# A change to a kernel

A Trainium2 kernel in raw Bass. Each change is traced through the code before it is run; then its result is given, and at the end why.

## The inputs

From the reference program:

~~~python
D_MODEL = 1024
BATCH = 1
SEQ = 256
DEPTH = 2
GLA_HEADS = 4
GLA_DK = 64
GLA_DV = 128
GLA_KEY = GLA_HEADS * GLA_DK
GLA_VAL = GLA_HEADS * GLA_DV
GATE_RANK = 16
GATE_NORMALIZER = 16.0
CHUNK = 64
CONV_CH = 512
CONV_WIDTH = 31
MIX_WIDTH = GLA_VAL + CONV_CH
IN_COLS = 2 * GLA_KEY + 2 * GLA_VAL + GATE_RANK + 2 * CONV_CH
D_FF = 2816
N_EXPERTS = 8
TOP_K = 2
N_DENSE = (DEPTH + 1) // 2
N_MOE = DEPTH // 2
EPS = 1e-6
kernel_name = "hybrid_gla_conformer_moe_trunk"
_drawn_inputs = setup_inputs
def setup_inputs(seed: int = 0) -> dict:
    key = jax.random.key(seed)
    ks = jax.random.split(key, 24)
    f32 = jnp.float32
    nrm = lambda k, s, sc: jax.random.normal(k, s, f32) * sc
    D = D_MODEL
    return {
        "x": jax.random.normal(ks[0], (BATCH, SEQ, D), f32),
        "ln1_w": 1.0 + nrm(ks[1], (DEPTH, D), 0.02),
        "w_in": nrm(ks[2], (DEPTH, D, IN_COLS), D ** -0.5),
        "w_gate_up": nrm(ks[3], (DEPTH, GATE_RANK, GLA_KEY), GATE_RANK ** -0.5),
        "b_gate": nrm(ks[4], (DEPTH, GLA_KEY), 0.1),
        "gla_norm_w": 1.0 + nrm(ks[5], (DEPTH, GLA_DV), 0.02),
        "conv_w": nrm(ks[6], (DEPTH, CONV_WIDTH, CONV_CH), CONV_WIDTH ** -0.5),
        "conv_b": nrm(ks[7], (DEPTH, CONV_CH), 0.02),
        "cn_w": 1.0 + nrm(ks[8], (DEPTH, CONV_CH), 0.02),
        "cn_b": nrm(ks[9], (DEPTH, CONV_CH), 0.02),
        "w_out": nrm(ks[10], (DEPTH, MIX_WIDTH, D), MIX_WIDTH ** -0.5),
        "ln2_w": 1.0 + nrm(ks[11], (DEPTH, D), 0.02),
        "wd_gate": nrm(ks[12], (N_DENSE, D, D_FF), D ** -0.5),
        "wd_up": nrm(ks[13], (N_DENSE, D, D_FF), D ** -0.5),
        "wd_down": nrm(ks[14], (N_DENSE, D_FF, D), D_FF ** -0.5),
        "w_router": nrm(ks[15], (N_MOE, D, N_EXPERTS), D ** -0.5),
        "we_gate": nrm(ks[16], (N_MOE, N_EXPERTS, D, D_FF), D ** -0.5),
        "we_up": nrm(ks[17], (N_MOE, N_EXPERTS, D, D_FF), D ** -0.5),
        "we_down": nrm(ks[18], (N_MOE, N_EXPERTS, D_FF, D), D_FF ** -0.5),
        "final_norm_w": 1.0 + nrm(ks[19], (D,), 0.02),
    }
def setup_inputs(seed=0):
    import zlib
    import numpy as np
    out = dict(_drawn_inputs(seed))
    spreads = {}
    factors = {}
    for name, (base, spread) in spreads.items():
        noise = np.random.default_rng([zlib.crc32(name.encode()), seed]).standard_normal(out[name].shape)
        drawn = base * np.exp(spread * noise) if base else spread * noise
        out[name] = __import__('jax').numpy.asarray(drawn.astype(out[name].dtype))
    for name, factor in factors.items():
        out[name] = (out[name] * factor).astype(out[name].dtype)
    return out
~~~

## The kernel

This version passes the check below. Parts that the changes do not touch are left out, as marked.

~~~python
from contextlib import ExitStack
import concourse.bass as bass
from concourse import mybir
F32 = mybir.dt.float32
F32R = mybir.dt.float32r
I32 = mybir.dt.int32
U8 = mybir.dt.uint8
ALU = mybir.AluOpType
ACT = mybir.ActivationFunctionType
AX = mybir.AxisListType.X
P = 128
UNIT = 2048
# ... lines 13 to 17 left out
def trunk(nc, x, ln1_w, w_in, w_gate_up, b_gate, gla_norm_w, conv_w, conv_b, cn_w, cn_b, w_out,
          ln2_w, wd_gate, wd_up, wd_down, w_router, we_gate, we_up, we_down, final_norm_w, out):
    _, T, D = x.shape
    L, _, IN_COLS = w_in.shape
    RANK, KEY = w_gate_up.shape[1:]
    DV = gla_norm_w.shape[1]
    TAPS, CH = conv_w.shape[1:]
# ... lines 25 to 27 left out
    FF = wd_gate.shape[2]
    NE = w_router.shape[2]
    TT, KD, CT, KT = T // P, D // P, CH // P, KEY // P
    HALF = D // 2
# ... lines 32 to 35 left out
    IN_AT = {"Q": 0, "K": KEY, "CA0": OFF_CA, "CB0": OFF_CB, "CA1": OFF_CA + 256, "CB1": OFF_CB + 256,
# ... lines 37 to 41 left out
    N_MIX = N_IN + N_OUT
    CHUNKS = FF // 256
    N_FF = 3 * CHUNKS
    BASE = [0, N_MIX + N_FF]
    DENSE0 = N_MIX
    MOE0 = BASE[1] + N_MIX
# ... lines 48 to 55 left out
    EC = FF // 512 + 1
    plan = []
    for c in range(EC):
        parts = 2 if c < EC - 1 else 1
# ... lines 60 to 72 left out
    ITEMS = NE + EXTRA
    DIAGS = 6
    ctx = ExitStack()
    with ctx:
        def sem(name):
            return ctx.enter_context(nc.semaphore(name))
        def on(stack):
            return lambda name, shape, dt=F32: stack.enter_context(nc.sbuf_tensor(name, shape, dt))
        sb = on(ctx)
# ... lines 82 to 86 left out
        X = sb("X", [P, TT, D])
        t_hi = sb("t_hi", [P, KD, T], F32R)
        t_lo = sb("t_lo", [P, KD, T], F32R)
        lnw = sb("lnw", [P, D])
        ident = sb("ident", [P, P])
        ones = sb("ones", [P, P])
        masks = sb("masks", [P, 8, P], U8)
        taps = sb("taps", [P, L, TAPS, CT])
        NPV = KT + 3 * CT + 1
        pv = sb("pv", [P, L, NPV])
# ... lines 97 to 103 stand in the diff
        slot_of = sb("slot_of", [P, ITEMS + 1, TT])
        gate_of = sb("gate_of", [P, ITEMS + 1, TT])
# ... lines 106 to 112 left out
        pv_rows = sc("pv_rows", [P, P])
        gr_raw = sc("gr_raw", [P, L, KD, RANK])
        rt_raw = sc("rt_raw", [P, KD, NE])
# ... lines 116 to 127 left out
        Difs = sm("Difs", [P, 2, KT, T])
        cum = sm("cum", [P, KT, T])
        att = sm("att", [P, 2, 2 * TT, P])
# ... lines 131 to 136 left out
        c_rms = cum[:, 0, :]
        gr_t = Difs[0:RANK, 1, 0, :]
# ... lines 139 to 144 stand in the diff
        dg = sd("dg", [P, 512])
        dact = sd("dact", [P, 512])
# ... lines 147 to 152 left out
        xg = se("xg", [P, D])
        xs_hi, y_hi = (t_hi[:].rearrange("p a b -> p (a b)")[:, D * k:D * (k + 1)] for k in range(2))
        xs_lo, y_lo = (t_lo[:].rearrange("p a b -> p (a b)")[:, D * k:D * (k + 1)] for k in range(2))
        xs_hi, xs_lo = (a.rearrange("p (k j) -> p k j", j=P) for a in (xs_hi, xs_lo))
        eg = se("eg", [P, 512])
        eact = se("eact", [P, 512])
        eT_hi = se("eT_hi", [P, 4, P], F32R)
        eT_lo = se("eT_lo", [P, 4, P], F32R)
        sel = se("sel", [P, TT, P])
        selT = se("selT", [P, T], F32R)
        cur = se("cur", [P, TT])
        mark = se("mark", [P, TT, 2])
        slot_gate = se("slot_gate", [P, 1])
# ... lines 166 to 169 left out
        rout = se("rout", [P, 24, TT, NE])
        before = se("before", [P, P])
        slot_no = se("slot_no", [P, P])
        s4.close()
        YB = ctx.enter_context(nc.psum_tensor("YB", [P, 4, 512], F32))
        WBS = ctx.enter_context(nc.psum_tensor("WBS", [P, 4, 512], F32))
        WB = [WBS[:, i, :] for i in range(4)]
        raw_ready = [sem(f"raw_ready{i}") for i in range(RAW)]
        x_ready = [sem(f"x_ready{t}") for t in range(TT)]
        first_lnw_ready = sem("first_lnw_ready")
        rows_ready, lnw_ready = sem("rows_ready"), sem("lnw_ready")
# ... lines 181 to 191 stand in the diff
        conv_step = [sem(f"conv_step{c}") for c in range(CT)]
        gate_abs, gate_exp, gate_ln, gate_min, gate_sub, cum_ready = (sem(s) for s in ("gate_abs", "gate_exp", "gate_ln", "gate_min", "gate_sub", "cum_ready"))
        qk_ready, v_ready = sem("qk_ready"), sem("v_ready")
        dif_ready, decay_ready, qE_ready, kE_ready, level_done, level_read = (sem(s) for s in (
            "dif_ready", "decay_ready", "qE_ready", "kE_ready", "level_done", "level_read"))
        coarse_read = sem("coarse_read")
        o_done, o_squared, o_summed, o_rooted, o_inverted, og_ready, o_gated, o_turned, mix_hi, mix_lo = (sem(s) for s in (
            "o_done", "o_squared", "o_summed", "o_rooted", "o_inverted", "og_ready", "o_gated", "o_turned", "mix_hi", "mix_lo"))
# ... lines 200 to 206 stand in the diff
        cur_ready, sel_ready, gathered, xs_hi_ready, xs_lo_ready = (sem(s) for s in (
            "cur_ready", "sel_ready", "gathered", "xs_hi_ready", "xs_lo_ready"))
        picked_ready = sem("picked_ready")
        egate_ready, eact_ready, eT_done, eT_hi_ready, eT_lo_ready = (sem(s) for s in (
            "egate_ready", "eact_ready", "eT_done", "eT_hi_ready", "eT_lo_ready"))
        y_hi_ready, y_lo_ready, scattered, quad_added, selT_done, selT_ready = (sem(s) for s in (
# ... lines 213 to 221 left out
        PV_BG, PV_CB, PV_CW, PV_CBB, PV_GN = 0, KT, KT + CT, KT + 2 * CT, KT + 3 * CT
# ... lines 223 to 225 left out
        for w in range(max(TAPS - EARLY, BY_VECTOR)):
            DVE_CONV += [(c, w + EARLY) for c in (0, 1) if w + EARLY < TAPS] + [(2, w)] * (w < BY_VECTOR)
# ... lines 228 to 238 stand in the diff
            return n % RAW, n // RAW + 1
# ... lines 240 to 247 left out
        def _(sp):
# ... lines 249 to 258 left out
            def load(n, src, k):
                slot, _ = slot_use(n)
                if n >= RAW:
                    sp.wait_ge(unit_used, used(n - RAW))
                sp.dma_start(raw[slot][:].rearrange("p (k c) -> p k c", k=k), src).then_inc(raw_ready[slot], 16)
            def load_mixer(l):
                for j, name in enumerate(ORDER[l]):
                    c0 = IN_AT[name]
                    load(BASE[l] + j, w_in[l, :, c0:c0 + 256].rearrange("(k p) c -> p k c", p=P), 8)
# ... lines 268 to 273 stand in the diff
                    load(BASE[l] + N_IN + i, w_out[l, 256 * j:256 * (j + 1), :].rearrange("(k p) n -> p k n", p=P), 2)
# ... lines 275 to 302 left out
            sp.wait_ge(meta_ready, 1)
            last = sp.value_load(meta[0:1, 0:1], min_val=NE - 1, max_val=ITEMS - 1)
            with sp.If(last > NE - 1):
                with sp.Fori(NE - 1, last) as k:
# ... lines 307 to 313 stand in the diff
        @block.gpsimd
        def _(pool):
            steps = [0]
            def step(ins):
                steps[0] += 1
                ins.then_inc(pool_step, 1)
                pool.wait_ge(pool_step, steps[0])
# ... lines 321 to 367 left out
            for t in range(TT):
# ... lines 369 to 381 stand in the diff
                    fetch_rows(k + 1)
        @block.scalar
        def _(act):
            def hi(n, item=None):
# ... lines 386 to 390 left out
                else:
                    act.wait_ge(raw_ready[slot], item * (16 * N_FF // RAW) + 16 * use)
                    act.wait_ge(unit_used, item * N_FF + (n - MOE_RING + 1))
                act.activation(w_hi[:, hi_slot(n), :], raw[slot][:], ACT.Copy).then_inc(hi_ready, 1)
            preloads = []
# ... lines 396 to 403 stand in the diff
                for g in range(2):
                    q = 2 * t + g
                    act.wait_ge(h_turned, 4 * j + q + 1)
                    act.activation(t_hi[:, 4 * g:4 * g + 4, P * t:P * (t + 1)], turn_bank(j, q).rearrange("p (k t) -> p k t", k=4),
                                   ACT.Copy).then_inc(t_hi_ready, 1)
            def seam(j):
                preload(ACT.Sqrt)
                for t in range(TT):
                    act.wait_ge(added, TT * (j - 1) + t + 1)
                    square(j, t)
                    turned(j, t)
            def after_unit(n):
                act.wait_ge(unit_used, used(n))
# ... lines 417 to 547 left out
            turned(0, 1)
# ... lines 549 to 555 stand in the diff
            mixer(0)
# ... lines 557 to 584 left out
            while done < N_FF + 4:
                hi(d0 + done)
# ... lines 587 to 593 stand in the diff
            for g in range(2):
                act.wait_ge(gathered, g + 1)
                act.activation(xs_hi[:, 4 * g:4 * g + 4, :], YB[:, 2 + g, :].rearrange("p (k j) -> p k j", k=4), ACT.Copy).then_inc(
# ... lines 597 to 601 left out
            def y_part():
                act.activation(y_hi, YB[:, 0:2, :].rearrange("p a c -> p (a c)"), ACT.Copy, scale=slot_gate[:]).then_inc(y_hi_ready, 1)
# ... lines 604 to 632 left out
            act.wait_ge(meta_ready, 1)
            last = act.value_load(meta[0:1, 0:1], min_val=NE - 1, max_val=ITEMS - 1)
            with act.If(last > NE - 1):
# ... lines 636 to 647 stand in the diff
                slot, _ = slot_use(n)
# ... lines 649 to 653 left out
            def normalize(j, t):
                m = TT * j + t + 1
                dve.wait_ge(rooted, m)
                dve.reciprocal(rstd[:, t:t + 1], rstd[:, t:t + 1]).then_inc(inverted, 1)
                dve.wait_ge(inverted, m)
                if t == 0:
                    dve.wait_ge(lnw_ready if j else first_lnw_ready, 16 * max(j, 1))
                dve.scalar_tensor_tensor(out=h[:, t, :], in0=X[:, t, :], scalar=rstd[:, t:t + 1], in1=lnw[:],
                                         op0=ALU.mult, op1=ALU.mult).then_inc(normed, 1)
            def turned(j, t):
                for g in range(2):
                    q = 2 * t + g
                    dst = (slice(None), slice(4 * g, 4 * g + 4), slice(P * t, P * (t + 1)))
                    dve.wait_ge(t_hi_ready, 4 * j + q + 1)
                    dve.tensor_tensor(t_lo[dst], turn_bank(j, q).rearrange("p (k t) -> p k t", k=4), t_hi[dst].bitcast(F32),
                                      ALU.subtract).then_inc(t_lo_ready, 1)
            def residual(t):
                dve.tensor_tensor(X[:, t, :], X[:, t, :], YB[:, 2 * t:2 * t + 2, :].rearrange("p a c -> p (a c)"),
                                  ALU.add).then_inc(added, 1)
            def seam(j, n):
                dve.wait_ge(tile_done, j)
                residual(0)
                normalize(j, 0)
                turned(j, 0)
                after_unit(n)
                residual(1)
                normalize(j, 1)
                turned(j, 1)
            def after_unit(n):
                dve.wait_ge(unit_used, used(n))
            def mixer(l):
# ... lines 685 to 727 left out
                def level_read_out(n):
# ... lines 729 to 733 left out
                    for r in range(2):
                        bank = YB[:, 2 * (n % 2) + r, :]
                        ins = dve.copy_predicated(att[:, r], masks[:, n - 1:n, :].broadcast_to([P, 2 * TT, P]),
                                                  bank.rearrange("p (a i) -> p a i", i=P))
# ... lines 738 to 750 stand in the diff
                lo(b + 5)
# ... lines 752 to 847 left out
                for j in range(2):
                    chans = slice(HEADS + 2 * j, HEADS + 2 * j + 2)
                    dve.wait_ge(c_hi, 2 * l + j + 1)
                    dve.tensor_tensor(t_lo[:, chans, :], c_sq.rearrange("p (c t) -> p c t", c=CT)[:, 2 * j:2 * j + 2, :],
                                      t_hi[:, chans, :].bitcast(F32), ALU.subtract).then_inc(c_lo, 1)
                lo(b + N_MIX + 1)
            normalize(0, 0)
            turned(0, 0)
# ... lines 856 to 865 stand in the diff
            seam(1, DENSE0 - 1)
# ... lines 867 to 889 left out
            while done < N_FF + 4:
                lo(d0 + done)
# ... lines 892 to 904 stand in the diff
            wide = (P, TT, NE)
# ... lines 906 to 908 left out
            for e in range(NE):
# ... lines 910 to 918 stand in the diff
                step(dve.tensor_tensor(score, eq, prefer, ALU.mult))
                step(dve.tensor_reduce(top[:, :, 2 + k], score, AX, ALU.max))
                step(dve.tensor_tensor(onehot, score, each(top[:, :, 2 + k:3 + k]), ALU.is_equal))
# ... lines 922 to 929 stand in the diff
            step(dve.tensor_tensor(lead[:, :, 4], lead[:, :, 3], lead[:, :, 1], ALU.mult))
# ... lines 931 to 940 stand in the diff
                dve.wait_ge(cur_ready, count)
                for t in range(TT):
                    ins = dve.tensor_scalar(sel[:, t, :], slot_no[:], cur[:, t:t + 1], None, ALU.is_equal)
                ins.then_inc(sel_ready, 1)
            def take_picked(bank):
                dve.tensor_copy(picked[:], bank[:, 0:2]).then_inc(picked_ready, 1)
            def turn_rows(count):
# ... lines 948 to 961 stand in the diff
            prod = rout[:, 17:20].rearrange("p k t e -> p t k e")
# ... lines 963 to 971 left out
            step(dve.tensor_reduce(top[:, 0, 4:4 + EXTRA], prod[:, 0], AX, ALU.add))
# ... lines 973 to 1003 stand in the diff
                for u in range(N_FF):
# ... lines 1005 to 1038 left out
            last = dve.value_load(meta[0:1, 0:1], min_val=NE - 1, max_val=ITEMS - 1)
            with dve.If(last > NE - 1):
# ... lines 1041 to 1051 stand in the diff
                if item is None:
                    pe.wait_ge(hi_ready, n + 1)
                    pe.wait_ge(lo_ready, n + 1)
                else:
                    pe.wait_ge(hi_ready, item * N_FF + (n + 1))
                    pe.wait_ge(lo_ready, item * N_FF + (n + 1))
                return w_hi[:, hi_slot(n), :], w_lo[n % RAW][:]
            def channels_unit(n, bank, between=None):
                hi, lo = (w.rearrange("p (k c) -> p k c", k=KD) for w in unit(n))
# ... lines 1061 to 1093 left out
            def down_half(n, a_hi, a_lo, k0, t, first=False, last=False, between=None):
                hi, lo = (w.rearrange("p (k c) -> p k c", k=2) for w in unit(n))
                tok = slice(P * t, P * (t + 1))
                for k in range(2):
                    if k and between is not None:
                        between()
                    for a, w, s, e in ((a_hi, hi, True, False), (a_hi, lo, False, False), (a_lo, hi, False, True)):
                        for half in range(2):
                            ins = pe.matmul(YB[:, 2 * t + half, :], a[:, k0 + k, tok], w[:, k, HALF * half:HALF * (half + 1)],
                                            start=(first and k == 0 and s), stop=(last and k == 1 and e))
                if t == TT - 1:
                    ins.then_inc(unit_used, 1)
                elif last:
                    ins.then_inc(tile_done, 1)
# ... lines 1108 to 1119 left out
            def last_two(j, n, parts):
                for i, (a_hi, a_lo, k0) in enumerate(parts):
                    if j == 2:
                        pe.wait_ge(dT_hi_ready, CHUNKS - 1 + i)
                        pe.wait_ge(dT_lo_ready, CHUNKS - 1 + i)
                    else:
# ... lines 1126 to 1133 stand in the diff
                    q = 2 * t + g
                    if q == 2 and j:
                        pe.wait_ge(t_lo_ready, 4 * j + 2)
                    for k in range(4):
                        ins = pe.transpose(turn_bank(j, q)[:, P * k:P * (k + 1)], h[:, t, P * (4 * g + k):P * (4 * g + k + 1)], ident[:])
                    ins.then_inc(h_turned, 1)
            def turned(j, q):
                pe.wait_ge(t_hi_ready, 4 * j + q + 1)
                pe.wait_ge(t_lo_ready, 4 * j + q + 1)
            def mixer(l):
# ... lines 1144 to 1164 left out
                def level(n):
# ... lines 1166 to 1179 left out
                    for place, hp, js, is_ in pairs:
                        for r in range(2):
                            rows = slice(DK * r, DK * (r + 1))
                            bank = YB[:, 2 * (n % 2) + r, :]
# ... lines 1184 to 1189 left out
                tokens_tile("V0", 0, 2 * l)
                if l:
# ... lines 1192 to 1199 stand in the diff
                    tokens_tile("V0", 1)
                channels("CA0", between=gate_logits)
# ... lines 1202 to 1265 left out
                ins.then_inc(c_varied, 1)
# ... lines 1267 to 1277 stand in the diff
            tokens_half(n, WB[0], 0, 1)
# ... lines 1279 to 1283 left out
            for c in range(1, CHUNKS):
# ... lines 1285 to 1297 left out
                if c < CHUNKS - 1:
                    pe.wait_ge(dT_hi_ready, c)
                    pe.wait_ge(dT_lo_ready, c)
                    down_unit(n, dT_hi[:, (c - 1) % 2], dT_lo[:, (c - 1) % 2], 0, c == 1)
# ... lines 1302 to 1325 stand in the diff
                    for t in range(TT):
                        ins = pe.matmul(bank[:, P * k:P * (k + 1)], h[:, t, cs], sel[:, t, :], start=(t == 0), stop=(t == TT - 1))
                ins.then_inc(gathered, 1)
            def scatter(r, bank):
                t, half = divmod(r, 2)
                cs = slice(HALF * half, HALF * (half + 1))
                tok = slice(P * t, P * (t + 1))
                pe.matmul(bank, selT[:, tok], y_hi[:, cs], start=True, stop=False)
                pe.matmul(bank, selT[:, tok], y_lo[:, cs], start=False, stop=True).then_inc(scattered, 1)
            def pick(bank):
                for t in range(TT):
                    ins = pe.matmul(bank[:, 0:2], sel[:, t, :], mark[:, t, :], start=(t == 0), stop=(t == TT - 1))
# ... lines 1338 to 1351 stand in the diff
                        k0 = 4 * part
                        hi, lo = (w.rearrange("p (k c) -> p k c", k=nk) for w in (hi, lo))
                        bank = WB[(0 if what == "gate" else 2) + c % 2][:, 0:width]
# ... lines 1355 to 1359 left out
                    else:
                        if part == 0:
# ... lines 1362 to 1370 stand in the diff
                                                    start=(first and s), stop=(last and e))
                    ins.then_inc(unit_used, 1)
# ... lines 1373 to 1400 left out
            last = pe.value_load(meta[0:1, 0:1], min_val=NE - 1, max_val=ITEMS - 1)
# ... lines 1402 to 1411 stand in the diff
    import numpy as np
# ... lines 1413 to 1424 left out
~~~

## The check

Each version is built for the chip and then run in the instruction-level simulator with its race detector on. The run must end, and the outputs must be finite and agree with the reference within bounds. A version can fail by a data race, a semaphore race, a deadlock, NaN or inf, wrong values, a read of memory that it has not written, or a refusal by the build. The simulator fills memory that was never written with NaN and refuses most reads of bytes that still belong to an earlier tile.

## Change 1, to the kernel above

~~~diff
--- before.py
+++ after.py
@@ -97,7 +97,7 @@
         gr_hi = sb("gr_hi", [P, L, KD, RANK], F32R)
         gr_lo = sb("gr_lo", [P, L, KD, RANK], F32R)
         wgu = sb("wgu", [RANK, L, KEY])
-        rt = sb("rt", [P, KD, 2 * NE], F32R)
+        rt = sb("rt", [P, KD, NE])
         eps = sb("eps", [P, 1])
         ss = sb("ss", [P, TT])
         rstd = sb("rstd", [P, TT])
@@ -139,6 +139,7 @@
         cgate = acc[:, 2:4, :]
         diag = sm("diag", [P, DIAGS, P])
         o_ss = sm("o_ss", [P, TT * HEADS])
+        xT = [Difs[:].rearrange("p a k t -> p (a k t)"), att[:].rearrange("p r a i -> p (r a i)")]
         s2.close()
         s3 = ExitStack()
         sd = on(s3)
@@ -181,11 +182,12 @@
         small_ready = sem("small_ready")
         hi_ready, lo_ready, unit_used = sem("hi_ready"), sem("lo_ready"), sem("unit_used")
         pool_step, consts_ready, turned_rows, params_ready = sem("pool_step"), sem("consts_ready"), sem("turned_rows"), sem("params_ready")
-        small_hi, small_lo = sem("small_hi"), sem("small_lo")
+        small_hi, small_lo, router_ready = sem("small_hi"), sem("small_lo"), sem("router_ready")
         squared, rooted, inverted, normed = sem("squared"), sem("rooted"), sem("inverted"), sem("normed")
         h_turned, t_hi_ready, t_lo_ready = sem("h_turned"), sem("t_hi_ready"), sem("t_lo_ready")
         tile_done = sem("tile_done")
         added = sem("added")
+        half_done, half_added, x_turned, xT_ready = sem("half_done"), sem("half_added"), sem("x_turned"), sem("xT_ready")
         gr_done, gr_copied, logit_done = (sem(s) for s in ("gr_done", "gr_copied", "logit_done"))
         cgate_ready, cu_ready, pads_ready = (sem(s) for s in ("cgate_ready", "cu_ready", "pads_ready"))
         diag_ready, diag_used = sem("diag_ready"), sem("diag_used")
@@ -200,7 +202,8 @@
         c_summed, c_centred, c_squared, c_varied, c_rooted, c_inverted, c_scaled, c_silu, c_hi, c_lo = (sem(s) for s in (
             "c_summed", "c_centred", "c_squared", "c_varied", "c_rooted", "c_inverted", "c_scaled", "c_silu", "c_hi", "c_lo"))
         dgate_ready, dact_ready, dT_hi_ready, dT_lo_ready = (sem(s) for s in ("dgate_ready", "dact_ready", "dT_hi_ready", "dT_lo_ready"))
-        counts_done, xs_half_ready = sem("counts_done"), sem("xs_half_ready")
+        counts_done, xs_half_ready, xs_lo_half_ready = sem("counts_done"), sem("xs_half_ready"), sem("xs_lo_half_ready")
+        y_half_done, end_hi, end_lo, end_scaled, end_root = (sem(s) for s in ("y_half_done", "end_hi", "end_lo", "end_scaled", "end_root"))
         d_turned = sem("d_turned")
         logits_done, route_step, lead_exp, choice_ready, places_done, meta_ready, lead_ready = (sem(s) for s in (
             "logits_done", "route_step", "lead_exp", "choice_ready", "places_done", "meta_ready", "lead_ready"))
@@ -228,11 +231,11 @@
         PE_CONV = [(3, w) for w in range(TAPS)] + [(2, w) for w in range(BY_VECTOR, TAPS)]
         STEPS = [TAPS, TAPS, BY_VECTOR + 1, 1]
         IN_BANK = {"V0": 0, "V1": 3, "CA0": 1, "CB0": 2, "CA1": 1, "CB1": 2, "G0": 0, "G1": 1}
-        TURN_BANKS = [[0, 1, 1, 2], [0, 1, 1, 3]]
+        TURN_BANKS = [[0, 1, 1, 2], [0, 1, 1, 3], [0, 1, 1, 2], [0, 1, 2, 3]]
         def in_bank(name):
             return YB[:, 2 + "QK".index(name), :] if name in "QK" else WB[IN_BANK[name]]
         def turn_bank(j, q):
-            return WB[TURN_BANKS[j == 1][q]]
+            return WB[TURN_BANKS[j][q]]
         def o_banks(k):
             return WBS[:, k:k + 2, :].rearrange("p a c -> p (a c)")
         def slot_use(n):
@@ -268,6 +271,7 @@
                     if l == 0 and j == 0:
                         for layer in range(L):
                             small(layer)
+                        sp.dma_start(pv_rows[L * NPV:L * NPV + KD, :], ln2_w[1].rearrange("(k p) -> k p", p=P)).then_inc(rows_ready, 16)
                         sp.dma_start(wgu[:], w_gate_up.rearrange("l r c -> r l c")).then_inc(small_ready, 16)
                         sp.dma_start(rt_raw[:], w_router[0].rearrange("(k p) e -> p k e", p=P)).then_inc(small_ready, 16)
                 for i, j in enumerate([0, 1, 2, 3]):
@@ -307,7 +311,7 @@
                     e = sp.value_load(meta[0:1, bass.ds(k - (NE - 2), 1)], min_val=0, max_val=NE - 1)
                     load_expert(e, k + 1)
             for t in range(TT):
-                sp.wait_ge(normed, 4 * TT + t + 1)
+                sp.wait_ge(normed, 4 * TT + [1, 3][t])
                 sp.dma_start(out[0, P * t:P * (t + 1), :], h[:, t, :]).then_inc(out_stored, 16)
             sp.wait_ge(out_stored, 16 * TT)
         norm_weights = [ln1_w[0], ln2_w[0], ln1_w[1], ln2_w[1], final_norm_w]
@@ -369,13 +373,13 @@
                 pool.wait_ge(normed, 3 * TT + t + 1)
                 pool.dma_start(h_rows[P * t:P * (t + 1), :], h[:, t, :]).then_inc(h_stored, 16)
             pool.wait_ge(h_stored, 16 * TT)
-            pool.wait_ge(meta_ready, 1)
             def fetch_rows(i):
                 pool.wait_ge(rows_ready_at, i + 1)
                 pool.sem_inc(rows_taken, 1)
                 pool.indirect_dma_start(xg[:], None, h_rows[:, :], bass.IndirectOffsetOnAxis(rows_at[:, 0:1], 0)).then_inc(xg_ready, 16)
             for i in range(NE):
                 fetch_rows(i)
+            pool.wait_ge(meta_ready, 1)
             last = pool.value_load(meta[0:1, 0:1], min_val=NE - 1, max_val=ITEMS - 1)
             with pool.If(last > NE - 1):
                 with pool.Fori(NE - 1, last) as k:
@@ -396,8 +400,8 @@
             def preload(func):
                 act.activation(idle[:, len(preloads):len(preloads) + 1], eps[:], func)
                 preloads.append(func)
-            def square(j, t):
-                act.activation(h[:, t, :], X[:, t, :], ACT.Square, accum_out=ss[:, t:t + 1]).then_inc(squared, 1)
+            def square(j, t, unread=None):
+                act.activation(h[:, t, :] if unread is None else unread, X[:, t, :], ACT.Square, accum_out=ss[:, t:t + 1]).then_inc(squared, 1)
                 act.wait_ge(squared, TT * j + t + 1)
                 act.activation(rstd[:, t:t + 1], ss[:, t:t + 1], ACT.Sqrt, scale=1.0 / D, bias=eps[:]).then_inc(rooted, 1)
             def turned(j, t):
@@ -549,7 +553,6 @@
             act.wait_ge(small_ready, 16 * (L + 2))
             for l in range(L):
                 act.activation(gr_hi[:, l], gr_raw[:, l], ACT.Copy).then_inc(small_hi, 1)
-            act.activation(rt[:, :, 0:NE], rt_raw[:], ACT.Copy).then_inc(small_hi, 1)
             hi(1)
             hi(2)
             hi(3)
@@ -587,7 +590,10 @@
                 done += 1
             seam(2)
             mixer(1)
-            seam(3)
+            preload(ACT.Sqrt)
+            for t in range(TT):
+                act.wait_ge(added, TT * 2 + t + 1)
+                square(3, t)
             preload(ACT.Exp)
             act.wait_ge(lead_ready, 1)
             act.activation(rout[:, 12, :, 1], rout[:, 12, :, 0], ACT.Exp).then_inc(lead_exp, 1)
@@ -636,12 +642,19 @@
                 with act.Fori(NE - 1, last) as k:
                     next_two(k)
                     expert(k + 1, k)
-            act.wait_ge(unit_used, (last + 1) * N_FF + MOE0)
-            y_part()
+            for half in range(2):
+                if half:
+                    act.wait_ge(unit_used, (last + 1) * N_FF + MOE0)
+                else:
+                    act.wait_ge(y_half_done, last + 1)
+                act.activation(y_hi[:, HALF * half:HALF * (half + 1)], YB[:, half, :], ACT.Copy, scale=slot_gate[:]).then_inc(end_hi, 1)
             preload(ACT.Sqrt)
             for t in range(TT):
                 act.wait_ge(quad_added, last * 4 + 3 + 2 * t)
-                square(4, t)
+                square(4, t, [h[:, 0, :], xg[:]][t])
+            act.wait_ge(end_scaled, 1)
+            act.wait_ge(inverted, 5 * TT)
+            act.activation(h[:, 1, HALF:], h[:, 1, HALF:], ACT.Copy, scale=rstd[:, 1:2]).then_inc(normed, 1)
         @block.vector
         def _(dve):
             def lo(n, item=None):
@@ -738,13 +751,20 @@
                         ins.then_inc(level_read, 1)
                 if l:
                     lo(b + 4)
+                if l == 0:
+                    dve.wait_ge(turned_rows, L + 1)
+                    dve.tensor_copy(taps[:].rearrange("p l w c -> p (l w c)"), YB[:, 2, 0:L * TAPS * CT])
+                    ln_at = L * (TAPS * CT + NPV)
+                    dve.wait_ge(small_ready, 16 * (L + 2))
+                    dve.tensor_tensor(rt[:], rt_raw[:], YB[:, 2, ln_at:ln_at + KD].unsqueeze(2).broadcast_to([P, KD, NE]),
+                                      ALU.mult).then_inc(router_ready, 1)
+                    dve.tensor_copy(pv[:].rearrange("p l c -> p (l c)"),
+                                    YB[:, 2, L * TAPS * CT:L * (TAPS * CT + NPV)]).then_inc(params_ready, 1)
+                if l == 0:
+                    dve.wait_ge(router_ready, 1)
                 dve.wait_ge(gr_done, l + 1)
                 dve.tensor_copy(gr_t, YB[0:RANK, 0, 0:T]).then_inc(gr_copied, 1)
                 if l == 0:
-                    dve.wait_ge(turned_rows, L + 1)
-                    dve.tensor_copy(taps[:].rearrange("p l w c -> p (l w c)"), YB[:, 2, 0:L * TAPS * CT])
-                    dve.tensor_copy(pv[:].rearrange("p l c -> p (l c)"),
-                                    YB[:, 2, L * TAPS * CT:L * (TAPS * CT + NPV)]).then_inc(params_ready, 1)
                     lo(b + 2)
                     lo(b + 3)
                     lo(b + 4)
@@ -856,10 +876,9 @@
             normalize(0, 1)
             lo(0)
             turned(0, 1)
-            dve.wait_ge(small_hi, 3)
+            dve.wait_ge(small_hi, L)
             for l in range(L):
                 dve.tensor_tensor(gr_lo[:, l], gr_raw[:, l], gr_hi[:, l].bitcast(F32), ALU.subtract).then_inc(small_lo, 1)
-            dve.tensor_tensor(rt[:, :, NE:], rt_raw[:], rt[:, :, 0:NE].bitcast(F32), ALU.subtract).then_inc(small_lo, 1)
             lo(1)
             mixer(0)
             d0 = DENSE0
@@ -892,13 +911,30 @@
                 done += 1
             seam(2, BASE[1] - 1)
             mixer(1)
-            seam(3, MOE0 - 1)
+            def x_turn(q):
+                dve.wait_ge(x_turned, q + 1)
+                dve.tensor_copy(xT[q // 2][:, HALF * (q % 2):HALF * (q % 2 + 1)], turn_bank(3, q)).then_inc(xT_ready, 1)
+            dve.wait_ge(tile_done, 3)
+            residual(0)
+            x_turn(0)
+            x_turn(1)
+            normalize(3, 0)
+            for half in range(2):
+                if half:
+                    after_unit(MOE0 - 1)
+                else:
+                    dve.wait_ge(half_done, 1)
+                part = X[:, 1, HALF * half:HALF * (half + 1)]
+                dve.tensor_tensor(part, part, YB[:, 2 + half, :], ALU.add).then_inc([half_added, added][half], 1)
+            x_turn(2)
+            x_turn(3)
+            normalize(3, 1)
             steps = [0]
             def step(ins):
                 steps[0] += 1
                 ins.then_inc(route_step, 1)
                 dve.wait_ge(route_step, steps[0])
-            lg, eq, score, first, l2, second, comb, chosen, place, over, rank = (rout[:, k] for k in range(11))
+            eq, score, first, l2, second, comb, chosen, place, over, rank = (rout[:, k] for k in range(1, 11))
             lead = rout[:, 12]
             top = rout[:, 13]
             prefer = rout[:, 14]
@@ -910,9 +946,7 @@
                 ins = dve.memset(prefer[:, :, e:e + 1], float(NE - e))
             step(ins)
             dve.wait_ge(logits_done, 1)
-            parts = YB[:, 0, 0:TT * 2 * NE].rearrange("p (t a e) -> p t a e", t=TT, a=2)
-            step(dve.tensor_copy(lg, parts[:, :, 0, :]))
-            step(dve.tensor_tensor(lg, lg, parts[:, :, 1, :], ALU.add))
+            lg = YB[:, 0, 0:TT * NE].rearrange("p (t e) -> p t e", t=TT)
             def largest(values, k, onehot):
                 step(dve.tensor_reduce(top[:, :, k], values, AX, ALU.max))
                 step(dve.tensor_tensor(eq, values, each(top[:, :, k:k + 1]), ALU.is_equal))
@@ -922,8 +956,16 @@
             largest(lg, 0, first)
             step(dve.scalar_tensor_tensor(out=l2, in0=first, scalar=NEG, in1=lg, op0=ALU.mult, op1=ALU.add))
             largest(l2, 1, second)
-            dve.tensor_tensor(lead[:, :, 0], top[:, :, 1], top[:, :, 0], ALU.subtract).then_inc(lead_ready, 1)
             dve.tensor_tensor(chosen, first, second, ALU.add).then_inc(choice_ready, 1)
+            step(dve.tensor_tensor(lead[:, :, 5], top[:, :, 1], top[:, :, 0], ALU.subtract))
+            dve.tensor_tensor(lead[:, :, 0], lead[:, :, 5], rstd[:], ALU.mult).then_inc(lead_ready, 1)
+            dve.wait_ge(places_done, 1)
+            step(dve.scalar_tensor_tensor(out=place, in0=YB[:, 1, 0:TT * NE].rearrange("p (t e) -> p t e", t=TT), scalar=1.0,
+                                          in1=chosen, op0=ALU.add, op1=ALU.mult))
+            step(dve.tensor_scalar(place, place, -1.0, None, ALU.add))
+            for t in range(TT):
+                ins = dve.tensor_scalar(sel[:, t, :], slot_no[:], place[:, t, 0:1], None, ALU.is_equal)
+            ins.then_inc(sel_ready, 1)
             dve.wait_ge(lead_exp, 1)
             step(dve.tensor_scalar(lead[:, :, 2], lead[:, :, 1], 1.0, None, ALU.add))
             step(dve.reciprocal(lead[:, :, 3], lead[:, :, 2]))
@@ -931,10 +973,7 @@
             step(dve.tensor_tensor(first, first, each(lead[:, :, 3:4]), ALU.mult))
             step(dve.tensor_tensor(second, second, each(lead[:, :, 4:5]), ALU.mult))
             step(dve.tensor_tensor(comb, first, second, ALU.add))
-            dve.wait_ge(places_done, 1)
-            step(dve.scalar_tensor_tensor(out=place, in0=YB[:, 1, 0:TT * NE].rearrange("p (t e) -> p t e", t=TT), scalar=1.0,
-                                          in1=chosen, op0=ALU.add, op1=ALU.mult))
-            step(dve.tensor_scalar(place, place, -1.0, None, ALU.add))
+            dve.tensor_copy(mark[:, :, 1], comb[:, :, 0]).then_inc(cur_ready, 1)
             def select(item, count):
                 dve.tensor_copy(cur[:], slot_of[:, bass.ds(item, 1), :].rearrange("p o t -> p (o t)"))
                 dve.tensor_copy(mark[:, :, 1], gate_of[:, bass.ds(item, 1), :].rearrange("p o t -> p (o t)")).then_inc(cur_ready, 1)
@@ -948,14 +987,33 @@
                 dve.wait_ge(picked_ready, count)
                 dve.tensor_scalar(selT[:], token_row[:], picked[:, 0:1], None, ALU.is_equal)
                 dve.tensor_copy(slot_gate[:], picked[:, 1:2]).then_inc(selT_ready, 1)
-            for t in range(TT):
-                ins = dve.tensor_scalar(sel[:, t, :], slot_no[:], place[:, t, 0:1], None, ALU.is_equal)
-            ins.then_inc(sel_ready, 1)
-            dve.tensor_copy(mark[:, :, 1], comb[:, :, 0]).then_inc(cur_ready, 1)
             step(dve.tensor_copy(slot_of[:, 0:NE, :].rearrange("p e t -> p t e"), place))
             step(dve.tensor_copy(gate_of[:, 0:NE, :].rearrange("p e t -> p t e"), comb))
+            def y_part(count):
+                dve.wait_ge(y_hi_ready, count)
+                dve.scalar_tensor_tensor(out=y_lo, in0=YB[:, 0:2, :].rearrange("p a c -> p (a c)"), scalar=slot_gate[:],
+                                         in1=y_hi.bitcast(F32), op0=ALU.mult, op1=ALU.subtract).then_inc(y_lo_ready, 1)
+            def xs_part(count):
+                for g, ready in enumerate((xs_half_ready, xs_hi_ready)):
+                    half = slice(4 * g, 4 * g + 4)
+                    dve.wait_ge(ready, count)
+                    dve.tensor_tensor(xs_lo[:, half, :], WB[2 * g].rearrange("p (k j) -> p k j", k=4),
+                                      xs_hi[:, half, :].bitcast(F32), ALU.subtract).then_inc([xs_lo_half_ready, xs_lo_ready][g], 1)
+            def add_quad(r, count, bank):
+                t, half = divmod(r, 2)
+                dve.wait_ge(scattered, count)
+                dve.wait_ge(quad_added, count)
+                dst = X[:, t, HALF * half:HALF * (half + 1)]
+                dve.tensor_tensor(dst, dst, bank, ALU.add).then_inc(quad_added, 1)
+            for g, ready in enumerate((xs_half_ready, xs_hi_ready)):
+                half = slice(4 * g, 4 * g + 4)
+                dve.wait_ge(ready, 1)
+                dve.tensor_tensor(xs_lo[:, half, :], YB[:, 2 + g, :].rearrange("p (k j) -> p k j", k=4),
+                                  xs_hi[:, half, :].bitcast(F32), ALU.subtract).then_inc([xs_lo_half_ready, xs_lo_ready][g], 1)
+            dve.wait_ge(selT_done, 1)
+            take_picked(WB[1])
             dve.wait_ge(counts_done, 1)
-            step(dve.tensor_scalar(over[:, 0, :], YB[:, 3, 0:NE], float(P), None, ALU.is_gt))
+            step(dve.tensor_scalar(over[:, 0, :], WB[2][:, 0:NE], float(P), None, ALU.is_gt))
             step(dve.tensor_tensor_scan(rank[:, 0, :], ones[:, 0:NE], over[:, 0, :], 0.0, ALU.mult, ALU.add))
             shape3 = [P, EXTRA, NE]
             pick = rout[:, 15:17].rearrange("p a t e -> p (a t) e")[:, 0:EXTRA, :]
@@ -973,31 +1031,6 @@
             step(dve.tensor_scalar(top[:, 0, 4:4 + EXTRA], top[:, 0, 4:4 + EXTRA], -1.0, float(NE), ALU.mult, ALU.add))
             step(dve.tensor_scalar(meta[:, 1:1 + EXTRA], top[:, 0, 4:4 + EXTRA], float(NE - 1), None, ALU.min))
             dve.tensor_scalar(meta[:, 0:1], rank[:, 0:1, NE - 1], float(NE - 1), None, ALU.add).then_inc(meta_ready, 1)
-            def y_part(count):
-                dve.wait_ge(y_hi_ready, count)
-                dve.scalar_tensor_tensor(out=y_lo, in0=YB[:, 0:2, :].rearrange("p a c -> p (a c)"), scalar=slot_gate[:],
-                                         in1=y_hi.bitcast(F32), op0=ALU.mult, op1=ALU.subtract).then_inc(y_lo_ready, 1)
-            def xs_part(count):
-                for g, ready in enumerate((xs_half_ready, xs_hi_ready)):
-                    half = slice(4 * g, 4 * g + 4)
-                    dve.wait_ge(ready, count)
-                    ins = dve.tensor_tensor(xs_lo[:, half, :], WB[2 * g].rearrange("p (k j) -> p k j", k=4),
-                                            xs_hi[:, half, :].bitcast(F32), ALU.subtract)
-                ins.then_inc(xs_lo_ready, 1)
-            def add_quad(r, count, bank):
-                t, half = divmod(r, 2)
-                dve.wait_ge(scattered, count)
-                dve.wait_ge(quad_added, count)
-                dst = X[:, t, HALF * half:HALF * (half + 1)]
-                dve.tensor_tensor(dst, dst, bank, ALU.add).then_inc(quad_added, 1)
-            for g, ready in enumerate((xs_half_ready, xs_hi_ready)):
-                half = slice(4 * g, 4 * g + 4)
-                dve.wait_ge(ready, 1)
-                ins = dve.tensor_tensor(xs_lo[:, half, :], YB[:, 2 + g, :].rearrange("p (k j) -> p k j", k=4),
-                                        xs_hi[:, half, :].bitcast(F32), ALU.subtract)
-            ins.then_inc(xs_lo_ready, 1)
-            dve.wait_ge(selT_done, 1)
-            take_picked(WB[1])
             dve.memset(started[:, 0:1], 0.0).then_inc(eact_ready, 1)
             dve.memset(started[:, 1:2], 0.0).then_inc(quad_added, 1)
             def expert(i, prev):
@@ -1041,11 +1074,23 @@
                 with dve.Fori(NE - 1, last) as k:
                     next_two(k)
                     expert(k + 1, k)
-            y_part(last + 1)
-            for r in range(4):
-                add_quad(r, last * 4 + (r + 1), WB[r])
-            for t in range(TT):
-                normalize(4, t)
+            for half in range(2):
+                cols = slice(HALF * half, HALF * (half + 1))
+                dve.wait_ge(end_hi, half + 1)
+                dve.scalar_tensor_tensor(out=y_lo[:, cols], in0=YB[:, half, :], scalar=slot_gate[:], in1=y_hi[:, cols].bitcast(F32),
+                                         op0=ALU.mult, op1=ALU.subtract).then_inc(end_lo, 1)
+            for n, r in enumerate((0, 1, 2, 3)):
+                t, half = divmod(r, 2)
+                dve.wait_ge(scattered, last * 4 + (n + 1 if n in (0, 3) else 3))
+                dst = X[:, t, HALF * half:HALF * (half + 1)]
+                dve.tensor_tensor(dst, dst, WB[r], ALU.add).then_inc(quad_added, 1)
+            dve.tensor_tensor(h[:, 1, HALF:], X[:, 1, HALF:], lnw[:, HALF:], ALU.mult).then_inc(end_scaled, 1)
+            normalize(4, 0)
+            dve.wait_ge(rooted, 5 * TT)
+            dve.reciprocal(rstd[:, 1:2], rstd[:, 1:2]).then_inc(inverted, 1)
+            dve.wait_ge(inverted, 5 * TT)
+            dve.scalar_tensor_tensor(out=h[:, 1, 0:HALF], in0=X[:, 1, 0:HALF], scalar=rstd[:, 1:2], in1=lnw[:, 0:HALF],
+                                     op0=ALU.mult, op1=ALU.mult).then_inc(normed, 1)
         @block.tensor
         def _(pe):
             def unit(n, item=None):
@@ -1126,8 +1171,30 @@
                         pe.wait_ge(c_hi, 2 * (j // 2) + 1 + i)
                         pe.wait_ge(c_lo, 2 * (j // 2) + 1 + i)
                     down_half(n + i, a_hi, a_lo, k0, 0, last=(i == 1))
+                if j == 3:
+                    down_half(n, *parts[0], 1, between=lambda: turn_x(0, range(2)))
+                    down_last(n + 1, *parts[1])
+                    return
                 for i, (a_hi, a_lo, k0) in enumerate(parts):
                     down_half(n + i, a_hi, a_lo, k0, 1, last=(i == 1), between=(lambda: turn_h(j, 0)) if i else None)
+            def down_last(n, a_hi, a_lo, k0):
+                hi, lo = (w.rearrange("p (k c) -> p k c", k=2) for w in unit(n))
+                for half in range(2):
+                    for k in range(2):
+                        for a, w in ((a_hi, hi), (a_hi, lo), (a_lo, hi)):
+                            ins = pe.matmul(YB[:, 2 + half, :], a[:, k0 + k, P:T], w[:, k, HALF * half:HALF * (half + 1)],
+                                            start=False, stop=(k == 1 and a is a_lo))
+                    ins.then_inc([half_done, unit_used][half], 1)
+            def turn_x(t, halves):
+                for g in halves:
+                    if t and g == 0:
+                        pe.wait_ge(half_added, 1)
+                    else:
+                        pe.wait_ge(added, 2 * TT + t + 1)
+                    for k in range(4):
+                        c0 = P * (4 * g + k)
+                        ins = pe.transpose(turn_bank(3, 2 * t + g)[:, P * k:P * (k + 1)], X[:, t, c0:c0 + P], ident[:])
+                    ins.then_inc(x_turned, 1)
             def turn_h(j, t):
                 pe.wait_ge(normed, TT * j + t + 1)
                 for g in range(2):
@@ -1192,8 +1259,8 @@
                     tokens_tile("V1", 0)
                     turn_h(2, 1)
                 if l == 0:
-                    pe.wait_ge(small_hi, 3)
-                    pe.wait_ge(small_lo, 3)
+                    pe.wait_ge(small_hi, L)
+                    pe.wait_ge(small_lo, L)
                 narrow(YB[0:RANK, 0, 0:T], gr_hi[:, l], gr_lo[:, l], 2 * l).then_inc(gr_done, 1)
                 if l == 0:
                     turn_params()
@@ -1267,11 +1334,12 @@
                 down_unit(b + N_IN + 1, t_hi, t_lo, 2, False)
                 last_two(2 * l + 1, b + N_IN + 2, [(t_hi, t_lo, HEADS), (t_hi, t_lo, HEADS + 2)])
             def turn_params():
-                pe.wait_ge(rows_ready, 16 * 6 * L)
+                pe.wait_ge(rows_ready, 16 * (6 * L + 1))
                 for l in range(L):
                     n = TAPS * CT
                     pe.transpose(YB[:, 2, n * l:n * (l + 1)], tap_rows[0:n, l, :], ident[0:n, 0:n]).then_inc(turned_rows, 1)
-                pe.transpose(YB[:, 2, L * n:L * (n + NPV)], pv_rows[0:L * NPV, :], ident[0:L * NPV, 0:L * NPV]).then_inc(turned_rows, 1)
+                m = L * NPV + KD
+                pe.transpose(YB[:, 2, L * n:L * n + m], pv_rows[0:m, :], ident[0:m, 0:m]).then_inc(turned_rows, 1)
             pe.wait_ge(pool_step, 2)
             mixer(0)
             n = DENSE0
@@ -1302,24 +1370,32 @@
                     n += 1
             last_two(2, n, [(dT_hi[:, c % 2], dT_lo[:, c % 2], 0) for c in (CHUNKS - 2, CHUNKS - 1)])
             mixer(1)
-            for t in range(TT):
-                if t:
-                    turn_h(3, 1)
-                for k in range(KD):
-                    tok = slice(P * t, P * (t + 1))
-                    if k in (0, 4):
-                        turned(3, 2 * t + k // 4)
-                    dst = YB[:, 0, 2 * NE * t:2 * NE * (t + 1)]
-                    pe.matmul(dst, t_hi[:, k, tok], rt[:, k, :], start=(k == 0), stop=False)
-                    ins = pe.matmul(dst[:, 0:NE], t_lo[:, k, tok], rt[:, k, 0:NE], start=False, stop=(k == KD - 1))
-            ins.then_inc(logits_done, 1)
+            def logits(t, g):
+                pe.wait_ge(xT_ready, 2 * t + g + 1)
+                for k in range(4 * g, 4 * g + 4):
+                    ins = pe.matmul(YB[:, 0, NE * t:NE * (t + 1)], xT[t][:, P * k:P * (k + 1)], rt[:, k, :],
+                                    start=(k == 0), stop=(k == KD - 1))
+                return ins
+            def unread(count):
+                hi, _ = unit(MOE0, 0)
+                for _ in range(count):
+                    pe.matmul(WB[0], hi[:, 0:P], hi[:, 0:512], start=True, stop=True)
+            turn_x(1, [0])
+            pe.wait_ge(router_ready, 1)
+            logits(0, 0)
+            turn_x(1, [1])
+            logits(0, 1)
+            logits(1, 0)
+            logits(1, 1).then_inc(logits_done, 1)
+            unread(9)
             pe.wait_ge(choice_ready, 1)
             ch = rout[:, 7]
             pe.matmul(YB[:, 1, 0:NE], before[:], ch[:, 0, :], start=True, stop=True)
             pe.matmul(YB[:, 1, NE:2 * NE], ones[:], ch[:, 0, :], start=True, stop=False)
             pe.matmul(YB[:, 1, NE:2 * NE], before[:], ch[:, 1, :], start=False, stop=True).then_inc(places_done, 1)
-            pe.matmul(YB[:, 3, 0:NE], ones[:], ch[:, 0, :], start=True, stop=False)
-            pe.matmul(YB[:, 3, 0:NE], ones[:], ch[:, 1, :], start=False, stop=True).then_inc(counts_done, 1)
+            pe.matmul(WB[2][:, 0:NE], ones[:], ch[:, 0, :], start=True, stop=False)
+            pe.matmul(WB[2][:, 0:NE], ones[:], ch[:, 1, :], start=False, stop=True).then_inc(counts_done, 1)
+            unread(2)
             def gather(g, bank):
                 for k in range(4):
                     cs = slice(P * (4 * g + k), P * (4 * g + k + 1))
@@ -1338,14 +1414,14 @@
                 ins.then_inc(selT_done, 1)
             pe.wait_ge(sel_ready, 1)
             gather(0, YB[:, 2, :])
-            pe.wait_ge(meta_ready, 1)
             gather(1, YB[:, 3, :])
             pe.wait_ge(cur_ready, 1)
             pick(WB[1])
             def expert(i, prev):
-                pe.wait_ge(xs_hi_ready, i + 1)
-                pe.wait_ge(xs_lo_ready, i + 1)
                 for u, (what, c, part) in enumerate(plan):
+                    if u < 2:
+                        pe.wait_ge([xs_half_ready, xs_hi_ready][u], i + 1)
+                        pe.wait_ge([xs_lo_half_ready, xs_lo_ready][u], i + 1)
                     hi, lo = unit(MOE0 + u, i)
                     if what != "down":
                         width, nk = (512, 4) if c < EC - 1 else (256, 8)
@@ -1362,9 +1438,17 @@
                             pe.wait_ge(eT_hi_ready, i * EC + (c + 1))
                             pe.wait_ge(eT_lo_ready, i * EC + (c + 1))
                         hi, lo = (w.rearrange("p (k c) -> p k c", k=2) for w in (hi, lo))
-                        for k in range(2):
+                        if u == N_FF - 1:
+                            for half in range(2):
+                                for k in range(2):
+                                    for a, w in ((eT_hi, hi), (eT_hi, lo), (eT_lo, hi)):
+                                        ins = pe.matmul(YB[:, half, :], a[:, k, :], w[:, k, HALF * half:HALF * (half + 1)],
+                                                        start=False, stop=(k == 1 and a is eT_lo))
+                                if half == 0:
+                                    ins.then_inc(y_half_done, 1)
+                        for k in range(2 if u < N_FF - 1 else 0):
                             f = 2 * part + k
-                            first, last = c == 0 and f == 0, c == EC - 1 and k == 1
+                            first, last = c == 0 and f == 0, False
                             for a, w, s, e in ((eT_hi, hi, True, False), (eT_hi, lo, False, False), (eT_lo, hi, False, True)):
                                 for half in range(2):
                                     ins = pe.matmul(YB[:, half, :], a[:, f, :], w[:, k, HALF * half:HALF * (half + 1)],
@@ -1402,10 +1486,11 @@
             with pe.If(last > NE - 1):
                 with pe.Fori(NE - 1, last) as k:
                     expert(k + 1, k)
-            pe.wait_ge(y_hi_ready, last + 1)
-            pe.wait_ge(y_lo_ready, last + 1)
-            for r in range(4):
-                scatter(r, WB[r])
+            for half in range(2):
+                pe.wait_ge(end_hi, half + 1)
+                pe.wait_ge(end_lo, half + 1)
+                for t in range(TT):
+                    scatter(2 * t + half, WB[2 * t + half])
 _INS = ['x', 'ln1_w', 'w_in', 'w_gate_up', 'b_gate', 'gla_norm_w', 'conv_w', 'conv_b', 'cn_w', 'cn_b', 'w_out',
         'ln2_w', 'wd_gate', 'wd_up', 'wd_down', 'w_router', 'we_gate', 'we_up', 'we_down', 'final_norm_w']
 def kernel(**inputs):
~~~

### Trace

1. Hunks in order.
- `rt` becomes F32 `[P, KD, NE]`, no hi/lo halves.
- `xT` aliases `Difs` and `att`.
- New semaphores: `router_ready`, `half_done`, `half_added`, `x_turned`, `xT_ready`, `xs_lo_half_ready`, `y_half_done`, `end_*`.
- `TURN_BANKS` gets four rows.
- sp: eight extra rows of `pv_rows`; store waits `normed` 4*TT+[1,3].
- pool: `meta_ready` wait moved after the fetches.
- act: `square` gains a target; rt copy removed; seam(3) reduced; the ending is halved.
- dve: parameter copies moved earlier, rt scaled, x_turn, routing on raw logits, reordered selection, new end.
- pe: `down_last`, `turn_x`, `logits`, `unread`, counts to WB[2], gather without the meta wait, halved last down unit, scatter by halves.

2. Shapes of `xT`. `Difs` [P,2,KT,T] with KT=2, T=256 gives 1024 fp32; `att` [P,2,2*TT,P] = 2·4·128 = 1024. Each holds 1024 columns for one token tile. Both die before mixer(1)'s output projection, which is ordered through `tile_done` 3; `cum` holds c_rms, `gr_t` is Difs row 1, read earlier. The slices `HALF*(q%2)` fill 0:512 and 512:1024. Closed.

3. pv_rows rows: NPV = 2+12+1 = 15, L*NPV = 30, plus 8 = 38 ≤ 128. Transpose output columns: L*n = 2·124 = 248, to 286 ≤ 512. `ln_at` = 2·(124+15) = 278, 278:286. Right. rows_ready 16·(6L+1) = 208: twelve row loads plus one. Does any other wait on `rows_ready` use the old total? None is printed. The extra load sits on the queue before the wgu load. Closed.

4. DVE order in mixer(0). Params copy now precedes the `gr_done` wait. PE issues `narrow(...).then_inc(gr_done)` and then `turn_params()`; neither needs `gr_copied` in between on the printed lines, and DVE's turned_rows wait is met by PE regardless. The moved DVE reads touch bank YB 2. PE's turned_rows reaches 3 = L+1, so no transpose into the bank remains. `small_ready` 16·(L+2): two small(l) loads, wgu and rt, the count ACT also uses. Is `in_bank("Q")` = YB 2 read earlier? The write order narrow, turn_params is unchanged. `router_ready` is also waited by PE before the logits. Closed.

5. Does `rt_raw` live in a scratch region reused early? DVE now reads it in mixer(0) rather than in the prologue. `sc(...)` scratch holds pv_rows, gr_raw, rt_raw; `Difs`, `cum`, `att` come from `sm`, a different stack, likely overlaying. pv_rows was already read in mixer(0) by turn_params. The first writer of a mixer tile at that address is the danger. On DVE, `dve.wait_ge(router_ready, 1)` stands before the `gr_t` copy, the first Difs write, so same-engine writes there are ordered after the read. Writers on ACT and pool, and any DVE write in lines 685-727, are left out; params_ready after rt's read covers ACT consumers of pv. The deliberate `if l == 0: dve.wait_ge(router_ready, 1)` matches an overlay of Difs over rt_raw. Closed as far as the lines show.

6. small_hi now counts L = 2 and small_lo L = 2; DVE waits L, PE waits L. No 3 remains in the printed text. Closed.

7. Seam 3 on PE: last_two(3): down_half for tile 0 twice, the second with last=True, incs `tile_done` to 3. DVE residual(0) gives added 5 = 2·TT+0+1. `turn_x(0, range(2))` is called once, between k=0 and k=1 of `down_half(n, ..., 1)`, and writes TURN_BANKS[3] = WB 0,1; both halves wait added 5. Its banks were last read for `mix_hi` and `mix_lo`, before c_hi/c_lo, which PE waits for in last_two. down_half at t=1 increments unit_used once, at its end. down_last: half 0 → half_done, half 1 → unit_used. Unit_used count remains one each. YB bank 2 finishes before `half_done`; DVE reads bank 2 while PE writes bank 3: different banks. Starts: start=False throughout, accumulation set up by earlier units. Good.

8. turn_x(1,[0]) waits half_added 1 and writes WB[2]; turn_x(1,[1]) waits added 2·TT+2 = 6, writes WB[3]. added: residual(0) = 5, half 1 = 6. ACT waits added 5, 6 for square(3,t). For t=1, X columns 0:512 written by the half_added op and 512: by the added op; in-order engine completion with `then_inc` on both. A reader ACT waits only on added 6. DVE is strict FIFO, and the earlier op retires before the later one's increment. PE waits turn_x(1,[0]) on half_added for k 0..3, columns 0:512. Right.

9. PE order: turn_x(1,[0]), then logits(0,0) waits xT_ready 1. DVE: x_turn(0), x_turn(1), normalize(3,0), halves, x_turn(2), x_turn(3). normalize(3,0) waits rooted 7, from ACT added 5: no cycle. It waits lnw. h tile 0 is written; h needed elsewhere? Transposes now read X. Closed.

10. Logits bank YB 0: region cols NE*t. logits(0,0), logits(0,1) is a complete group; logits(1,0) start clears the bank's bits, not data; tile 0's group is finished. YB 0 readers: residual(0) before added 5. Closed. Routing scale: x·ln2 dot w, without rstd, which is positive, so argmax unchanged; `lead = (l2-l1)*rstd`. NEG masking: first*NEG + lg holds if NEG is large. Raw logits of magnitude a few: fine. DVE reads rstd after normalize(3,1) inverted it; `step` waits order this.

11. `unread(9)` writes WB[0] with MOE0's weights through `unit(MOE0, 0)`. Its item=0 waits hi_ready ≥ MOE0-less? `item * N_FF + (n+1)` = MOE0+1, same count. hi and lo of MOE0: does ACT issue hi(MOE0) before its `lead_ready` wait? Those are among left-out lines or in the prologue of mixer(1). Old text shows `seam(3)` with no hi call after it, and dve's `seam(3, MOE0-1)` with no lo after it until the left-out lines. After routing, the first `lo(MOE0)` could come only in lines 652+ or mixer(1), whose layer-0 peer has `lo(b + N_MIX + 1)` at the mixer's end, so units b+N_MIX and b+N_MIX+1 = MOE0, MOE0+1 are converted in mixer(1). That answers it. WB[0] reader: x_turn(0) copied before xT_ready 1, which PE has waited. M=128, N=512 F32R, one bank: legal, and finite.

12. Counts on WB[2]: last read x_turn(2), xT_ready 3, PE waited in logits(1,0). unread(2) writes WB[0] again. pick writes WB[1]; x_turn(1) done. selT_done covers turning. The expert's WB use: banks gate 0+c%2, up 2+c%2. First unit of expert 0 gate c=0 → WB[0]; up → WB[2] is read by DVE `over` step after counts_done. Does PE wait for that read before its up matmul into WB[2]? DVE order: xs_lo parts, take_picked(WB[1]), over read of WB[2], ... meta_ready, then eact_ready memset. PE formerly waited `meta_ready` before gather(1); that wait is removed. PE's expert waits for xs_lo_ready 1, which DVE issues before reading WB[2]. Gate c=0 has two parts and up follows.

13. Is there a guard? Lines 1355-1359, left out, sit between `bank = WB[...]` and the `else`; whether first use of a bank is guarded there is not shown, and the DVE's `started` memset of eact_ready after meta_ready is the initial credit: `dve.memset(started[:, 0:1], 0.0).then_inc(eact_ready, 1)`. A gate/up wait on eact_ready that needs the +1 credit at i=0, c=0 is plausible, and the memset stands after the WB[2] read. If that count of one extra exists for such a wait on PE, up's first write is ordered after `over`. Similarly WB[1], read by `take_picked`. PE's next gathering/turning follows.

14. Pool: fetch_rows before meta_ready; rows_ready_at waits stay. ACT reads meta after its own wait. The sp engine waits meta_ready itself. Closed.

15. End. last down unit in every expert: half 0 closes with y_half_done (i+1; ACT waits last+1 since items 0..last), half 1's final matmul gives unit_used at the common `ins.then_inc(unit_used, 1)`; `ins` remains half 1's last. k0 for c=EC-1: eT k 0,1. Bank 0 read while bank 1 written: separate. ACT y_hi needs the previous scatter's y_hi reads finished: PE scatter precedes in its queue, y_half_done follows it.

16. Scatter order at the end: (0,0)→WB0, (2)→WB2, then 1, 3. Counts: r=0 waits base+1; r=1 waits +3, r=2 +3, r=3 +4. Correct: WB1 is third. WB banks free: ACT's and DVE's reads of them come before `end_hi` and `end_lo`, which PE awaits. quad_added: earlier total last*4+1; ACT waits last*4+3+2t: after r=1 → +3, after r=3 → +5. Right. add_quad's self-wait removed: regions of X differ.

17. ACT square(4,1,xg): xg reads by PE turning finished. xg is [P, D]. square(4,0) writes h[:,0]; h readers (gather) are done. DVE writes h[:,1,512:] after r=3 add without a wait: X write by quad r=3, then read on the same engine with no semaphore. `dve.tensor_tensor(dst, dst, WB[r])...then_inc(quad_added)` followed directly by `h[:,1,HALF:] = X[:,1,HALF:]*lnw`. The Trainium skill (VectorE, DRAIN section) says a same-engine read-after-write with no semaphore can see the tail stale. Does anything intervene? After the loop's n=3, r=3 has dst = X[:,1,512:1024], and the next instruction reads exactly it. The new version has no `quad_added` wait there; `normalize` used to wait on rooted, which implied it. Elsewhere the author places waits for just this: `step`, `router_ready` and the wait on inverted. lnw's load is waited only in normalize(4,0), after this read: `dve.wait_ge(lnw_ready, 16*4)` also comes later. The lnw load for the final norm is issued after normed of seam 3, long earlier in time, but, unless left-out lines order it, unordered with this DVE read; no prior DVE wait reaches lnw_ready 64 in print.

18. Other places: x_turn(2) has cross-engine ordering; taps copy precedes consumers by params_ready. `take_picked` before `turn_rows` waits picked_ready. mark's copy and comb step are ordered by step.

19. Ranking: the X read in `end_scaled` against the quad add on the same engine, and the lnw read before its wait, both occur on every run. Either is an unordered access that the detector would report, unless left-out lines order it. Forecast: data race.

Verdict before the run: it fails with a data race (chance of passing: 15 in 100).

### Result

The version failed with a data race.

~~~text
RaceCondition: Single-core race (core 0)
READ(X) without proper synchronization with prior op WRITE(X) which is DVE instruction #952, but this READ is only synchronized with DVE instructions through #948.
Prior Instruction I-5419 : DVE TensorTensor wait:S[scattered]>=R[DVE_tmp_5416] out=[dt.float32@X_set+1536:[[2048, 128], [1, 512]]] in=[dt.float32@X_set+1536:[[2048, 128], [1, 512]], dt.float32@WBS_set+1536:[[2048, 128], [1, 512]]] op=AluOpType.add  update:S[quad_added]++1
Current Instruction I-5420 : DVE TensorTensor out=[dt.float32@h_set+1536:[[2048, 128], [1, 512]]] in=[dt.float32@X_set+1536:[[2048, 128], [1, 512]], dt.float32@lnw_set+512:[[1024, 128], [1, 512]]] op=AluOpType.mult  update:S[end_scaled]++1
~~~

## Trying a fix

Step 17 found it: I-5419, DVE #952, is the `r = 3` add, and I-5420 the `end_scaled` multiply reading X from column 1536, ordered only through #948. The repair waits for `quad_added` `last * 4 + 5`, and for `lnw_ready` 64 on that multiply's other input.

~~~diff
--- before.py
+++ after.py
@@ -1085,4 +1085,6 @@
                 dst = X[:, t, HALF * half:HALF * (half + 1)]
                 dve.tensor_tensor(dst, dst, WB[r], ALU.add).then_inc(quad_added, 1)
+            dve.wait_ge(quad_added, last * 4 + 5)
+            dve.wait_ge(lnw_ready, 16 * 4)
             dve.tensor_tensor(h[:, 1, HALF:], X[:, 1, HALF:], lnw[:, HALF:], ALU.mult).then_inc(end_scaled, 1)
             normalize(4, 0)
~~~

The memset gives `quad_added` 1, the earlier items 4 each and the last four adds 4, so `last * 4 + 5` is reached exactly when I-5419 has finished; ACT waits for the same total. `lnw_ready` 64 is what `normalize(4, 0)` already awaits, so no new deadlock is expected. The later reads of X and `rstd` follow `rooted` or `inverted`. What remains is a fault in the ending that the stop hid, which the printed counts do not suggest. Chance of passing: 88 in 100.

The patched version passed the check.

The run confirms that the X pair was the fault; it was not run on a chip. The patch cures it and gives up only issuing the multiply before its adds complete. The need of the `lnw_ready` wait, taken earlier than in `normalize(4, 0)`, is unproven. "The later reads of X and `rstd` follow `rooted` or `inverted`" misses ACT's `square(4, t)`, whose X reads follow `quad_added`. No other place to mend shows in print.

## Why change 1 failed

The rule comes from the Trainium skill's VectorE page: on the Vector engine, program order and DRAIN do not make a read-after-write safe. Before the change, apart from the adds, the ending read X on that engine only inside `normalize(4, t)`, after `dve.wait_ge(rooted, m)`, a count that ACT raised after its own `quad_added` wait.

For a chip, the skill measured stale data for a `[P,1]` scalar operand and for a copy of the just-written tail. A full 512-column reread at the same pace is neither, so harm is possible but unsettled (not run).

The trace in hindsight. The forecast of a data race was right. The first finding of step 17, the unguarded reread of `X[:, 1, HALF:]`, decided it. Step 17 wrongly lists `router_ready` among the waits for a reread: that wait stands before the `gr_t` write, which reuses `Difs` and is no read of `rt`, and step 5 takes it to guard the bytes of `rt_raw`. The reason in step 16, "regions of X differ", covers only the last four adds against each other. Each of them also rereads a quarter of X that the previous item's adds wrote; that older write is ordered through `end_lo`, which PE awaits before the scatters, and `scattered`. The second finding is not settled. Step 17 calls the lnw load "unordered with this DVE read", and step 19 says "Either is an unordered access that the detector would report". The message reports only the X read, and the patched version adds both waits at once. The ordering of that load may stand in left-out lines. Steps 2, 5, 11 and 13 rested on left-out lines or a guess: the last uses of `Difs` and `att`, the scratch overlay, the conversion of unit MOE0, and the `eact_ready` credit guarding WB[2]. The patched version keeps those printed lines, so no race, hang or wrong value from them showed in the simulator.

To carry over. When a change makes a Vector instruction reread what an earlier Vector instruction wrote, look for a wait or an explicit drain between them that passes only after the write has completed. Check also whether the replaced code had such a wait, as `rooted` gave it here.
